# A change to a kernel

A Trainium2 kernel in raw Bass. Each change is traced through the code before it is run; then its result is given, and at the end why.

## The inputs

From the reference program:

~~~python
D_MODEL = 1024
BATCH = 1
SEQ = 256
DEPTH = 2
DEC_BATCH = 8
DEC_SEQ = 8
PAST_LEN = 256
PAGE_SIZE = 128
N_A_LAYERS = DEPTH // 2
N_B_LAYERS = DEPTH - N_A_LAYERS
A_HEADS = 8
A_DV = D_MODEL // A_HEADS
A_DK = A_DV // 2
A_HK = A_HEADS * A_DK
A_HV = A_HEADS * A_DV
A_PROJ = 2 * A_HK + 2 * A_HV + 2 * A_HEADS
MLSTM_CHUNK = 64
B_HEADS = 8
B_HD = D_MODEL // B_HEADS
B_HW = B_HEADS * B_HD
MOBA_BLOCK = 256
MOBA_TOPK = 3
PROMPT_Q_BLOCK = 16
D_FF = 2816
EPS = 1e-6
kernel_name = "yoco_mlstm_moba_macaron_step"
F32 = jnp.float32
_drawn_inputs = setup_inputs
def setup_inputs(seed: int = 0) -> dict:
    key = jax.random.key(seed)
    ks = jax.random.split(key, 24)
    n_pages = PAST_LEN // PAGE_SIZE
    n_pool = (DEC_BATCH * n_pages * 5) // 4
    nrm = jax.random.normal
    x_prompt = nrm(ks[0], (BATCH, SEQ, D_MODEL), F32)
    x_sample = nrm(ks[1], (DEC_BATCH, DEC_SEQ, D_MODEL), F32)
    state_c = 0.1 * nrm(ks[2], (N_A_LAYERS, DEC_BATCH, A_HEADS, A_DK, A_DV), F32)
    state_n = 0.1 * nrm(ks[3], (N_A_LAYERS, DEC_BATCH, A_HEADS, A_DK), F32)
    state_m = 0.5 * nrm(ks[4], (N_A_LAYERS, DEC_BATCH, A_HEADS), F32)
    cache_k = nrm(ks[5], (n_pool, PAGE_SIZE, B_HEADS, B_HD), F32)
    cache_v = nrm(ks[6], (n_pool, PAGE_SIZE, B_HEADS, B_HD), F32)
    page_table = jax.random.permutation(ks[7], n_pool)[:DEC_BATCH * n_pages].reshape(DEC_BATCH, n_pages).astype(jnp.int32)
    g_norm = 1.0 + 0.02 * nrm(ks[8], (DEPTH, 3, D_MODEL), F32)
    w_ffn_in = nrm(ks[9], (DEPTH, 2, D_MODEL, 2 * D_FF), F32) * D_MODEL ** -0.5
    w_ffn_out = nrm(ks[10], (DEPTH, 2, D_FF, D_MODEL), F32) * D_FF ** -0.5
    w_in_a = nrm(ks[11], (N_A_LAYERS, D_MODEL, A_PROJ), F32) * D_MODEL ** -0.5
    b_gate_a = jnp.concatenate([0.1 * nrm(ks[12], (N_A_LAYERS, A_HEADS), F32),
                                3.0 + 0.1 * nrm(ks[13], (N_A_LAYERS, A_HEADS), F32)], axis=-1)
    g_head_a = 1.0 + 0.02 * nrm(ks[14], (N_A_LAYERS, A_HV), F32)
    w_out_a = nrm(ks[15], (N_A_LAYERS, A_HV, D_MODEL), F32) * A_HV ** -0.5
    g_kv = 1.0 + 0.02 * nrm(ks[16], (D_MODEL,), F32)
    w_kv = nrm(ks[17], (D_MODEL, 2 * B_HW), F32) * D_MODEL ** -0.5
    w_q_b = nrm(ks[18], (N_B_LAYERS, D_MODEL, B_HW), F32) * D_MODEL ** -0.5
    w_out_b = nrm(ks[19], (N_B_LAYERS, B_HW, D_MODEL), F32) * B_HW ** -0.5
    g_final = 1.0 + 0.02 * nrm(ks[20], (D_MODEL,), F32)
    return {"x_prompt": x_prompt, "x_sample": x_sample, "state_c": state_c, "state_n": state_n,
            "state_m": state_m, "cache_k": cache_k, "cache_v": cache_v, "page_table": page_table,
            "g_norm": g_norm, "w_ffn_in": w_ffn_in, "w_ffn_out": w_ffn_out, "w_in_a": w_in_a,
            "b_gate_a": b_gate_a, "g_head_a": g_head_a, "w_out_a": w_out_a, "g_kv": g_kv,
            "w_kv": w_kv, "w_q_b": w_q_b, "w_out_b": w_out_b, "g_final": g_final}
def setup_inputs(seed=0):
    import zlib
    import numpy as np
    out = dict(_drawn_inputs(seed))
    spreads = {}
    factors = {'g_head_a': 5.491, 'g_kv': 8.074, 'g_final': 8.649}
    for name, (base, spread) in spreads.items():
        noise = np.random.default_rng([zlib.crc32(name.encode()), seed]).standard_normal(out[name].shape)
        drawn = base * np.exp(spread * noise) if base else spread * noise
        out[name] = __import__('jax').numpy.asarray(drawn.astype(out[name].dtype))
    for name, factor in factors.items():
        out[name] = (out[name] * factor).astype(out[name].dtype)
    return out
~~~

## The kernel

This version passes the check below. Parts that the changes do not touch are left out, as marked.

~~~python
from contextlib import ExitStack
import concourse.bass as bass
from concourse import mybir
D = 1024
KT = D // 128
TP, NB, TS = 256, 8, 8
NS = NB * TS
T = TP + NS
FF = 2816
FK = FF // 128
HALF = FK // 2
H = 8
DK, DV = 64, 128
HP = H // 2
PAST, PAGE = 256, 128
NPG = PAST // PAGE
EPS = 1e-6
BIG = 3e38
PAIR = 2 * KT * 128
# ... lines 20 to 27 stand in the diff
P_G, P_HEAD, P_BI, P_BF = 0, 64, 72, 73
P_COLS = 74
N_A0, N_A1, N_A2, N_KV, N_B0, N_B1, N_B2, N_FIN = range(8)
# ... lines 31 to 34 left out
        self.eng, self.sem, self.n = eng, sem, 0
# ... lines 36 to 39 left out
def trunk_program(nc, w_in, w_out, w_a, w_oa, w_kv, w_q, w_ob, w_gate, x_in, par_in, con_in, row_in,
# ... lines 41 to 46 left out
    with ctx:
        def sb(name, shape, dt=f32, where=ctx):
            return where.enter_context(nc.sbuf_tensor(name, shape, dt))
        def sem(name):
            return ctx.enter_context(nc.semaphore(name))
# ... lines 52 to 57 left out
        rms = sb("rms", [128, T])
# ... lines 59 to 66 left out
        v_tok = sb("v_tok", [128, 3, H, DV + 1])
        con = sb("con", [128, C_COLS])
        row_room = sb("row_room", [128, R_COLS])
        row = row_room[0:8, :]
        sel = sb("sel", [40, H, 128], f32r)
# ... lines 72 to 74 left out
        pages = sb("pages", [1, NB * NPG], i32)
        mhalf = sb("mhalf", [128, 3])
        with ExitStack() as ov:
            with ExitStack() as own:
                qT = sb("qT", [128, HP, T], f32, own)
# ... lines 80 to 86 stand in the diff
                fz = sb("fz", [8, T], f32, own)
                fa = sb("fa", [8, T], f32, own)
                cb = sb("cb", [8, T], f32, own)
                cm = sb("cm", [8, T], f32, own)
                neg = sb("neg", [8, 384], f32, own)
                neg_hl = sb("neg_hl", [40, 384], f32r, own)
                mt = sb("mt", [8, T], f32, own)
                tmp = sb("tmp", [8, T], f32, own)
                mo = sb("mo", [8, 1 + NB], f32, own)
                dmat = sb("dmat", [128, 448], f32, own)
                pmat = sb("pmat", [128, 512], f32, own)
# ... lines 98 to 100 left out
                cpn = sb("cpn", [2 * DK, DV], f32, own)
# ... lines 102 to 113 left out
            with ExitStack() as own:
# ... lines 115 to 118 left out
                ss = sb("ss", [128, 4, PAST + SLOT], f32, own)
# ... lines 120 to 122 left out
                sst = sb("sst", [128, 3, 4], f32, own)
        early_keys = [[page_k[:, 0:1024], page_k[:, 1024:2048]], [work[:, 1536:2560], row_room[:, 0:1024]]]
        npp = pmat[0:1, :]
# ... lines 126 to 131 stand in the diff
        s_n0 = sem("state_n_loaded")
        s_pg = sem("page_table_loaded")
        s_set = sem("small_constants_set")
# ... lines 135 to 137 left out
        unit_done = sem("unit_multiplied")
        h_free = sem("h_chunk_last_multiplied")
        kv_used = sem("cache_unit_used")
        CACHE, EARLY = 2 * NB, 2
        early_loaded = [sem(f"early_key_unit_loaded{i}") for i in range(EARLY)]
        pair_free = sem("pair_banks_evacuated")
# ... lines 144 to 163 left out
        cp_out_s = sem("prompt_state_stored")
# ... lines 165 to 177 left out
        o_even = sem("output_gate_even_chunk_multiplied")
        o_kept = sem("output_gate_chunk_kept")
# ... lines 180 to 182 left out
        tr_free = sem("transposes_evacuated")
        kt_tr = sem("keys_transposed")
        kw_done = sem("weighted_keys_done")
        zero_done = sem("zeros_set")
        sel_set = sem("selector_zeros_set")
# ... lines 188 to 194 stand in the diff
        qm_done = sem("head_queries_spread")
# ... lines 196 to 201 stand in the diff
        den_done = sem("head_denominators_read")
        ssq_h = sem("head_squares_done")
        s_in = sem("head_scale_in_done")
# ... lines 205 to 234 left out
        at = 0
# ... lines 236 to 247 left out
        P_A = FK
# ... lines 249 to 270 left out
        def _(sp):
# ... lines 272 to 280 left out
            def ffn(f):
                base = raw_of(U_FFN[f])
                for k in range(RAW):
# ... lines 284 to 287 left out
                    if f == 0 and k == 1:
                        sp.dma_start(con[:, :], con_in).then_inc(s_con, 16)
# ... lines 290 to 316 left out
            def page_of(c, j):
                at = NPG * (c % NB) + j
# ... lines 319 to 326 left out
            sp.wait_ge(unit_done, U_Q)
# ... lines 328 to 340 left out
            sp.wait_ge(cp_out_s, 16 * H // 2)
            sp.wait_ge(s_out, 16 * 5)
        @block.tensor
        def _(pe):
# ... lines 345 to 348 left out
            def chunk(out, s, c):
                for kt in range(KT):
                    mm = chunk_part(out, s, c, kt)
                return mm
# ... lines 353 to 356 left out
            def split_at_kt(count):
                return lambda kt: pe.wait_ge(hl_done, count + kt + 1)
            def pair_unit(n, p, n_at, p_at, h_wait=None, between=None, added=None, last_of_h=False):
# ... lines 360 to 362 left out
                elif p_at >= 2:
                    pe.wait_ge(pair_free, p - 1)
                b = 2 * (p_at % 2)
                if h_wait is None and not last_of_h:
                    chunk(bank[b][:, 0:T], n_at % 2, 0)
                    chunk(bank[b + 1][:, 0:T], n_at % 2, 1).then_inc(unit_done, 1)
                else:
                    for kt in range(KT):
                        if kt == KT - 1 and between:
                            between()
                        if h_wait:
                            h_wait(kt)
                        for c in range(2):
                            mm = chunk_part(bank[b + c][:, 0:T], n_at % 2, c, kt)
                        if last_of_h and kt < KT - 1:
                            mm.then_inc(h_free, 1)
                    mm.then_inc(unit_done, 1)
# ... lines 380 to 393 left out
            def ffn(f, h_wait, between, behind=None, turned=0):
# ... lines 395 to 403 left out
                def out_chunk(m, m_at, wait_hidden):
# ... lines 405 to 407 left out
                    for part in range(2):
                        pe.wait_ge(lo_done, m * 2 + (u + FK + part + 1))
                        s = (u + FK + part) % 2
                        for kt in range(HALF):
# ... lines 412 to 414 left out
                            mm = passes(out, w_hi[:, s, kt * 128:kt * 128 + 128],
                                        w_lo[:, s, kt * 128:kt * 128 + 128],
                                        f_hi[:, g, :], f_lo[:, g, :], g == 0, g == FK - 1)
                        mm.then_inc(unit_done, 1)
                if turned:
                    pe.wait_ge(tr_free, turned)
# ... lines 421 to 426 left out
            def turn_values(p, v_unit):
                pe.wait_ge(pair_free, p + 1)
                for c in range(2):
                    g = groups[0]
                    groups[0] += 1
                    if g >= 2:
                        pe.wait_ge(tr_free, g - 1)
                    for t in range(3):
                        w = 128 if t < 2 else NS
                        mm = pe.transpose(bank[4 + g % 2][0:w, t * 128:t * 128 + 128],
                                          v_st[:, v_unit % 2, c, t * 128:t * 128 + w], ident)
                    mm.then_inc(tr_done, 1)
            ffn(0, split_at_kt(0), lambda: total(0))
            def gates():
                total(1)
                pe.wait_ge(wgg_done, KT)
                for kt in range(KT):
                    mm = pe.matmul(bank[7][0:40, 0:T], wg[:, kt, :], x[:, kt, :],
                                   start=(kt == 0), stop=(kt == KT - 1))
                mm.then_inc(gates_mm, 1)
            def turn_rows():
# ... lines 448 to 452 left out
                for a in range(4):
                    at = TP + 2 * TS * a
                    mm = pe.matmul(bank[6][SLOT * a:SLOT * a + SLOT, 384:392], rows[:, at:at + SLOT],
                                   ident[:, 96:104], start=True, stop=True, skip_group_check=True)
                mm.then_inc(rows_t, 1)
                pe.wait_ge(ac_done, 2)
                for half in range(2):
                    mm = pe.matmul(bank[7][:, 0:32], row[:, R_HALF + 128 * half:R_HALF + 128 * half + 128],
                                   ac_rhs[:, half, :, :].rearrange("k a h -> k (a h)"),
                                   start=(half == 0), stop=(half == 1))
                mm.then_inc(acb_mm, 1)
            def turn_keys(t):
# ... lines 465 to 468 left out
                w = 128 if t < 2 else NS
                for hp in range(HP):
                    mm = pe.transpose(bank[6 + t % 2][0:w, hp * 128:hp * 128 + 128],
                                      kT[:, hp, t * 128:t * 128 + w], ident)
                mm.then_inc(kt_tr, 1)
# ... lines 474 to 501 stand in the diff
                pe.wait_ge(p_done, h + 1)
                pe.wait_ge(qm_done, 2 * h + 2)
                pe.wait_ge(c0_load[h % 2], 16 * (h // 2 + 1))
                if h == 0:
                    pe.wait_ge(kw_done, 3)
                    pe.wait_ge(pair_free, P_A + 8)
                else:
                    pe.wait_ge(ot_done, 3 * h)
                pe.matmul(o[:, 0:W], pmat[:, 0:128], v_tok[:, 0, h, :], start=True, stop=True)
                pe.matmul(o[:, W:2 * W], pmat[:, 128:256], v_tok[:, 0, h, :], start=True, stop=False)
                pe.matmul(o[:, W:2 * W], pmat[:, 256:384], v_tok[:, 1, h, :], start=False, stop=True)
                for a in range(4):
                    pe.matmul(o[SLOT * a:SLOT * a + SLOT, 2 * W:3 * W], qm[:, h % 2, a, :], c0[:, h % 2, a, :],
# ... lines 515 to 522 stand in the diff
                    for t in range(2):
                        for g in range(2):
# ... lines 525 to 538 stand in the diff
                    pe.wait_ge(z_done, h)
                for t in range(2):
                    pe.transpose(bank[3][:, t * 128:t * 128 + 128], ot[:, t, :], ident)
                pe.matmul(bank[3][:, TP:T], ot[:, 2, :], spread_ident, start=True, stop=True).then_inc(ot_tr, 1)
            units(U_A, P_A, 0, 1, h_wait=split_at_kt(KT), between=gates)
            pe.wait_ge(x_ready, KT)
            units(U_A, P_A, 1, 4)
            turn_values(P_A + 2, 0)
            units(U_A, P_A, 4, 5)
            turn_values(P_A + 3, 1)
            units(U_A, P_A, 5, 6)
            turn_values(P_A + 4, 2)
            turn_rows()
            units(U_A, P_A, 6, 7)
            turn_values(P_A + 5, 3)
            turn_keys(0)
# ... lines 555 to 567 stand in the diff
                    for t in range(2):
                        pe.matmul(bank[4][0:1, :], ones[:, 0:1], kw[:, t, :], start=(t == 0), stop=(t == 1))
                    pe.matmul(bank[5][0:8, 0:8], con[0:64, C_LAST:C_LAST + 8], cols[0:64, 2, 64:72],
# ... lines 571 to 573 left out
            def gated_at_kt(kt):
                if kt == 2:
                    head_turn(H - 1)
# ... lines 577 to 583 stand in the diff
            units(U_KV, P_KV, 0, 1, h_wait=split_at_kt(4 * KT), between=lambda: total(3))
            pe.wait_ge(x_ready, 3 * KT)
            for k in range(1, 8):
# ... lines 587 to 600 left out
            def prompt_turn(h):
# ... lines 602 to 604 left out
                for i in range(3):
                    mm = pe.transpose(bank[6][:, i * 128:i * 128 + 128],
                                      pp[:, h % 2, i * 128:i * 128 + 128], ident)
                mm.then_inc(pr_t, 1)
# ... lines 609 to 620 left out
            def cache_scores(b):
# ... lines 622 to 626 left out
                for g in range(2):
                    out = bank[2 * g + b // 4]
                    if b < EARLY:
                        for j in range(NPG):
                            for k in range(QB):
                                c = (QB * g + k) * 128
                                mm = pe.matmul(out[SLOT * k:SLOT * k + SLOT, j * PAGE:j * PAGE + PAGE],
                                               q_spread[:, QB * g + k, b // 4, own], early_keys[b][j][:, c:c + 128],
                                               start=False, stop=(b % 4 == 3), skip_group_check=True)
                    else:
                        keys = raw[:, raw_of_cache(b) % RAW, :].rearrange("p (j h k) -> p j h k", j=NPG, h=H)
                        for k in range(QB):
                            mm = pe.matmul(out[SLOT * k:SLOT * k + SLOT, 0:PAST], q_spread[:, QB * g + k, b // 4, own],
                                           keys[:, :, QB * g + k, :], start=False, stop=(b % 4 == 3),
                                           skip_group_check=True)
                mm.then_inc(kv_used, 1)
            def turn_probs(i):
# ... lines 644 to 648 left out
                pe.transpose(bank[r][0:w, 256:384], ss[:, r, PAST + SLOT - w:PAST + SLOT], ident).then_inc(sm_t, 1)
            def cache_outputs(b):
# ... lines 651 to 661 left out
                for g in range(2):
                    r = 2 * g + q
                    for pg in range(NPG):
                        for k in range(QB):
                            v = pg * 1024 + (QB * g + k) * 128
                            mm = pe.matmul(outs[g][SLOT * k:SLOT * k + SLOT, :],
                                           p_spread[:, pg, r, k, own], raw[:, raw_at % RAW, v:v + 128],
                                           start=False, stop=(b % 4 == 3 and pg == 1), skip_group_check=True)
                    if g == 0 and b == NB - 1:
                        mm.then_inc(sm_og, 1)
                mm.then_inc(kv_used, 1)
            def turn_early_outputs():
                pe.wait_ge(sm_oc, 2)
                for g in range(2):
                    mm = pe.transpose(bank[4][:, g * 128:g * 128 + 128], o_rows[:, 2 * g, :], ident)
                mm.then_inc(sm_ot, 1)
# ... lines 678 to 685 left out
            pe.wait_ge(pair_free, P_Q + 3)
            pe.wait_ge(x_ready, 4 * KT)
            prompt_scores(0)
            pe.wait_ge(pair_free, P_Q + 4)
# ... lines 690 to 718 left out
            def attended_at_kt(kt):
                pe.wait_ge(pr_lo, kt + 1)
                pe.wait_ge(sm_lo, kt // 4 + 2)
# ... lines 722 to 725 left out
        def _(sc):
# ... lines 727 to 730 left out
            def split_half(n, n_at, r_val, part):
                w = width(n_at) // 2
                if part == 0:
                    sc.wait_ge(loaded[raw_of(n_at) % RAW], r_val)
                    if n_at >= 2:
                        sc.wait_ge(unit_done, n - 1)
                sc.activation(w_hi[:, n_at % 2, part * w:part * w + w],
                              raw[:, raw_of(n_at) % RAW, part * w:part * w + w], ACT.Copy).then_inc(hi_done, 1)
# ... lines 739 to 760 left out
            def hidden(f, k, k_at):
# ... lines 762 to 767 left out
                sc.activation(dst, up[:, k_at % 2, :], ACT.Copy).then_inc(hid_hi, 1)
# ... lines 769 to 790 left out
            def first_post():
# ... lines 792 to 795 left out
                for i in range(2):
                    sc.activation(sel[32 * i:32 * i + 8, :, :],
                                  ident[0:8, 0:8].unsqueeze(2).to_broadcast([8, H, 128]), ACT.Copy).then_inc(sel_done, 1)
            ffn(0, 1, N_A1, first_post, 0)
            def copy_values(count):
                for c in range(2):
# ... lines 802 to 806 left out
                    sc.activation(v_tok[0:NS, 2, h, 0:DV], b[0:NS, 256:384], ACT.Copy).then_inc(tr_free, 1)
            def tanh(c):
                sc.wait_ge(o_kept, c + 1)
                sc.activation(og[:, c, :], og[:, c, :], ACT.Tanh, scale=0.5).then_inc(tanh_done, 1)
# ... lines 811 to 828 left out
            sc.activation(neg_hl[0:8, :], neg[:, :], ACT.Copy).then_inc(neg_hi, 1)
# ... lines 830 to 836 left out
            sc.activation(cols[:, 0:2, :], bank[6][:, 0:256].rearrange("p (t r) -> p t r", t=2), ACT.Copy
                          ).then_inc(cols_done, 1)
            sc.activation(cols[0:NS, 2, 0:96], bank[6][0:NS, 256:352], ACT.Copy)
            sc.activation(cols[:, 2, 96:104], bank[6][:, 384:392], ACT.Copy).then_inc(cols_done, 1)
            sc.wait_ge(acb_mm, 1)
            sc.activation(acb[:, :, :], bank[7][:, 0:32].rearrange("p (a h) -> p a h", a=4), ACT.Copy
                          ).then_inc(cols_done, 1)
            split_at(U_A + 8)
            copy_values(3)
            def decay(h):
                sc.wait_ge(d_done, h + 1)
# ... lines 848 to 857 stand in the diff
                                  accum_out=ssqh[:, t:t + 1]).then_inc(ssq_h, 1)
            def head_scale(h):
                sc.wait_ge(s_pow, h + 1)
                if h >= 1:
                    sc.wait_ge(ot_tr, h)
                for t in range(3):
                    sc.activation(ot[:, t, :], bank[6][:, t * (DV + 1):t * (DV + 1) + DV], ACT.Copy,
                                  scale=scl[:, t:t + 1]).then_inc(ot_done, 1)
            def z_split(h):
                sc.wait_ge(z_done, h + 1)
                sc.activation(h_hi[:, h, :], og[:, h, :], ACT.Copy).then_inc(hh_done, 1)
# ... lines 869 to 871 left out
            for h in range(H):
# ... lines 873 to 876 left out
                else:
                    sc.wait_ge(unit_done, U_OA)
# ... lines 879 to 893 left out
            def resplit(norm, n, x_last, stage):
                for m in range(KT):
                    if m < KT - 1:
                        sc.wait_ge(h_free, (KT - 1) * stage + m + 1)
                    else:
                        sc.wait_ge(unit_done, n + 1)
# ... lines 900 to 902 left out
            def after_oa():
# ... lines 904 to 910 left out
                sc.wait_ge(cp_out_s, 16 * H // 2)
# ... lines 912 to 938 left out
            def prompt_copy(h):
# ... lines 940 to 942 left out
                sc.activation(pt[:, h % 2, :], bank[6][:, 0:384], ACT.Copy).then_inc(pr_tc, 1)
            def prompt_hi(h):
                sc.wait_ge(pr_o, h + 1)
                sc.activation(h_hi[:, h, 0:TP], bank[7][:, 0:TP], ACT.Copy).then_inc(pr_hi, 1)
# ... lines 947 to 954 left out
            def early_hi():
                sc.wait_ge(sm_ot, 1)
                sc.activation(h_hi[:, :, TP:TP + SLOT], bank[4][:, 0:256].rearrange("p (h x) -> p h x", h=H),
                              ACT.Copy).then_inc(sm_hi, 1)
            def late_hi(g):
                sc.wait_ge(sm_ot, g + 2)
                sc.activation(h_hi[:, 4 * g:4 * g + 4, TP + SLOT:T],
                              bank[5 - g][:, 0:128].rearrange("p (h x) -> p h x", h=QB),
                              ACT.Copy).then_inc(sm_hi, 1)
            for h in range(H):
# ... lines 965 to 970 left out
                if h == 5:
                    sc.wait_ge(kv_used, NB + 4)
# ... lines 973 to 1001 left out
        def _(ve):
# ... lines 1003 to 1023 left out
            def rms_of(j):
                ve.wait_ge(root_done, j + 1)
                ve.reciprocal(rms[:, :], root[:, :]).then_inc(rms_done, 1)
                ve.wait_ge(rms_done, j + 1)
            def scaled(f, k, k_at, p):
                b = 2 * ((P_FFN[f] + k_at) % 2)
                ve.wait_ge(unit_done, k + (U_FFN[f] + 1))
                ve.tensor_tensor(gate[:, k_at % 2, :], bank[b][:, 0:T], rms[:, :], ALU.mult).then_inc(gate_ready, 1)
                ve.tensor_tensor(up[:, k_at % 2, :], bank[b + 1][:, 0:T], rms[:, :], ALU.mult).then_inc(pair_free, 1)
            def hidden(f, k, k_at):
                c = k + FK * f
                ve.wait_ge(pair_free, k + (P_FFN[f] + 1))
# ... lines 1036 to 1044 left out
            def add_out(f, m):
                ve.wait_ge(unit_done, U_FFN[f] + FK + 2 * m + 2)
                ve.scalar_tensor_tensor(out=x[:, m, :], in0=bank[4 + m % 2][:, 0:T], scalar=0.5,
                                        in1=x[:, m, :], op0=ALU.mult, op1=ALU.add).then_inc(x_ready, 1)
            def add_pair(u, p, k):
                ve.wait_ge(unit_done, u + k + 1)
# ... lines 1051 to 1088 left out
            def project(k):
                b = 2 * ((P_A + k) % 2)
                ve.wait_ge(unit_done, U_A + k + 1)
                for c in range(2):
                    src = bank[b + c][:, 0:T]
                    if k < 2:
                        ins = ve.scalar_tensor_tensor(out=kT[:, 2 * k + c, 0:T], in0=src,
                                                      scalar=DK ** -0.5, in1=rms[:, :],
                                                      op0=ALU.mult, op1=ALU.mult)
                    elif k < 6:
                        if k >= 4 and c == 0:
                            ve.wait_ge(tr_done, 2 * (k - 3))
                        ins = ve.tensor_tensor(v_st[:, k % 2, c, :], src, rms[:, :], ALU.mult)
                    else:
                        ins = ve.tensor_tensor(qT[:, 2 * (k - 6) + c, :], src, rms[:, :], ALU.mult)
                ins.then_inc(pair_free, 1)
            def keep_gate(c):
                if c % 2:
# ... lines 1107 to 1113 stand in the diff
            add_out(0, KT - 1)
            split_at(U_A + 1)
            h_lo_of(KT - 1, N_A1, 2 * KT)
# ... lines 1117 to 1119 left out
            chain.link(ve.tensor_tensor(g40[:, :], bank[7][0:40, 0:T], rms[0:40, :], ALU.mult))
            ve.tensor_scalar(tmp[:, :], g40[0:8, :], par[0:8, P_BI:P_BI + 1], None, ALU.add)
            chain.link(ve.tensor_scalar(fz[:, :], g40[32:40, :], par[32:40, P_BF:P_BF + 1], None, ALU.add))
            ve.scalar_tensor_tensor(out=fa[:, :], in0=fz[:, :], scalar=-1.0, in1=fz[:, :],
                                    op0=ALU.mult, op1=ALU.max).then_inc(abs_done, 1)
# ... lines 1125 to 1140 left out
            ve.tensor_tensor(mt[:, :], cb[:, :], cm[:, :], ALU.add).then_inc(mt_done, 1)
# ... lines 1142 to 1156 left out
            ve.tensor_tensor(neg_hl[32:40, :], neg[:, :], neg_hl[0:8, :].bitcast(f32), ALU.subtract).then_inc(neg_lo, 1)
# ... lines 1158 to 1167 left out
            def weigh_keys(t):
                w = 128 if t < 2 else NS
                ve.wait_ge(kt_tr, t + 1)
                ve.tensor_tensor(kw[0:w, t, :].rearrange("p (h d) -> p h d", h=H),
                                 bank[6 + t % 2][0:w, :].rearrange("p (h d) -> p h d", h=H),
                                 cols[0:w, t, 32:40].unsqueeze(2).to_broadcast([w, H, DK]), ALU.mult
                                 ).then_inc(kw_done, 1)
            ve.wait_ge(cols_done, 2)
            weigh_keys(0)
            weigh_keys(1)
# ... lines 1178 to 1184 stand in the diff
                        in1=con[:, C_CAP + o[0]:C_CAP + o[1]], op0=ALU.add, op1=ALU.min)
                ins.then_inc(d_done, 1)
            def spread_queries(h):
                hp, r = h // 2, slice(64 * (h % 2), 64 * (h % 2) + 64)
                for half in range(2):
                    ve.tensor_tensor(
                        qm[64 * half:64 * half + 64, h % 2, :, 8 * half:8 * half + 8],
                        qT[r, hp, TP:T].rearrange("p (a s t) -> p a s t", a=4, s=2)[:, :, half, :],
# ... lines 1193 to 1200 stand in the diff
                chain.link(ve.tensor_scalar(den[:, :].unsqueeze(2), o3[:, :, DV:DV + 1], -1.0, None, ALU.mult))
                ve.tensor_tensor(den[:, :].unsqueeze(2), den[:, :].unsqueeze(2),
                                 o3[:, :, DV:DV + 1], ALU.max).then_inc(den_done, 1)
            def variances(h):
                ve.wait_ge(den_done, h + 1)
                chain.link(ve.tensor_tensor(den[:, :].unsqueeze(2), den[:, :].unsqueeze(2),
                                            cols[:, :, 96 + h:97 + h], ALU.max))
                chain.link(ve.scalar_tensor_tensor(out=den[:, :], in0=den[:, :], scalar=EPS, in1=den[:, :],
                                                   op0=ALU.mult, op1=ALU.mult))
                ve.wait_ge(ssq_h, 3 * h + 3)
# ... lines 1211 to 1223 stand in the diff
                ve.scalar_tensor_tensor(out=og[:, h, :], in0=bank[3][:, 0:T],
                                        scalar=par[:, P_HEAD + h:P_HEAD + h + 1], in1=og[:, h, :],
                                        op0=ALU.mult, op1=ALU.mult).then_inc(z_done, 1)
            def z_split(h):
                ve.wait_ge(hh_done, 2 * KT + h + 1)
                ve.tensor_tensor(h_lo[:, h, :], og[:, h, :], h_hi[:, h, :].bitcast(f32), ALU.subtract
# ... lines 1230 to 1233 left out
            project(7)
            split_at(U_A + 9)
            keep_gate(0)
# ... lines 1237 to 1246 stand in the diff
                    for k, part in HALVES.get(h, ()):
                        split_half(U_A + k, U_A + k, part)
                    keep_gate(h + 1)
# ... lines 1250 to 1266 left out
            ve.tensor_tensor(nn[:, :, :], n0[:, :, :], bank[6][0:8, :].rearrange("p (h d) -> p h d", h=H),
                             ALU.add).then_inc(n_done, 1)
# ... lines 1269 to 1275 left out
            def after_oa():
# ... lines 1277 to 1284 left out
                ve.wait_ge(cp_out_s, 16 * H // 2)
            ffn(1, N_KV, 4 * KT, after_oa)
            def kv_post(k):
                b = 2 * ((P_KV + k) % 2)
                ve.wait_ge(unit_done, U_KV + k + 1)
# ... lines 1290 to 1294 left out
                ins.then_inc(pair_free, 1)
# ... lines 1296 to 1309 left out
            def q_post(k):
                b = 2 * ((P_Q + k) % 2)
                ve.wait_ge(unit_done, U_Q + k + 1)
# ... lines 1313 to 1316 left out
                ins.then_inc(pair_free, 1)
# ... lines 1318 to 1328 left out
            ve.wait_ge(pair_free, P_Q + 4)
# ... lines 1330 to 1334 left out
            def prompt_bias(h):
# ... lines 1336 to 1338 left out
                ve.scalar_tensor_tensor(out=pp[:, h % 2, :], in0=con[:, C_ND:C_ND + 384], scalar=SLOPE[h],
                                        in1=bank[5][:, 0:384], op0=ALU.mult, op1=ALU.add).then_inc(pr_b, 1)
# ... lines 1341 to 1372 left out
            def last_rows():
                ve.wait_ge(kv_used, 2 * NB)
# ... lines 1375 to 1377 left out
            def early_lo():
                ve.wait_ge(sm_hi, 1)
                ve.tensor_tensor(h_lo[:, :, TP:TP + SLOT], bank[4][:, 0:256].rearrange("p (h x) -> p h x", h=H),
                                 h_hi[:, :, TP:TP + SLOT].bitcast(f32), ALU.subtract).then_inc(sm_lo, 1)
            def late_lo(g):
                ve.wait_ge(sm_hi, g + 2)
                ve.tensor_tensor(h_lo[:, 4 * g:4 * g + 4, TP + SLOT:T],
                                 bank[5 - g][:, 0:128].rearrange("p (h x) -> p h x", h=QB),
                                 h_hi[:, 4 * g:4 * g + 4, TP + SLOT:T].bitcast(f32), ALU.subtract).then_inc(sm_lo, 1)
# ... lines 1387 to 1418 left out
            for m in range(KT):
                ve.scalar_tensor_tensor(out=x[:, m, :], in0=x[:, m, :],
                                        scalar=par[:, P_G + KT * N_FIN + m:P_G + KT * N_FIN + m + 1],
                                        in1=rms[:, :], op0=ALU.mult, op1=ALU.mult).then_inc(y_done, 1)
        @block.gpsimd
        def _(gp):
            def add_squares(j):
                for m in range(KT):
# ... lines 1427 to 1432 left out
                    else:
                        gp.wait_ge(sum_done, c)
                        gp.tensor_tensor(sqsum[:, :], sqsum[:, :], sq[:, m % 2, :], ALU.add).then_inc(sum_done, 1)
            gp.memset(sel[:, :, :].bitcast(f32), 0.0).then_inc(sel_set, 1)
            gp.memset(epsc[:, :], EPS).then_inc(s_set, 1)
            gp.memset(mhalf[:, :], -0.5).then_inc(s_set, 1)
            gp.memset(v_tok[:, :, :, DV:DV + 1], 1.0).then_inc(s_set, 1)
            gp.memset(v_tok[:, 2, :, 0:DV], 0.0).then_inc(s_set, 1)
# ... lines 1441 to 1443 left out
            gp.wait_ge(unit_done, U_A)
            gp.memset(neg_hl[:, :].bitcast(f32), 0.0)
            gp.memset(rows[:, T:T + 2 * TS], 1.0)
            gp.memset(rows[:, 0:T], 0.0).then_inc(zero_done, 1)
            gp.memset(kT[:, :, T:384], 0.0).then_inc(zero_done, 1)
            gp.memset(cols[:, 2, :], 1.0).then_inc(zero_done, 1)
            gp.memset(pmat[:, 448:512], 0.0)
            gp.memset(qm[:, :, :, :], 0.0).then_inc(zero_done, 1)
            gp.dma_start(n0[:, :, :].rearrange("b h d -> b (h d)"), n0_in).then_inc(s_n0, 16)
            for h in range(2):
                gp.dma_start(c0[:, h, :, :], c0_in[h]).then_inc(c0_load[h], 16)
            gp.wait_ge(mo_done, 2)
# ... lines 1456 to 1465 stand in the diff
            keys_of(1)
            for h in range(H):
                gp.wait_ge(s_in, h + 1)
                gp.tensor_tensor(scl[:, :], var[:, :], mhalf[:, :], ALU.pow).then_inc(s_pow, 1)
                if h % 2 == 0:
                    gp.wait_ge(cp_done, h // 2 + 1)
                    gp.dma_start(cp_out[h:h + 2].rearrange("h d v -> (h d) v"), cpn[:, :]).then_inc(cp_out_s, 16)
                gp.wait_ge(cn_done, h + 1)
# ... lines 1474 to 1482 left out
            gp.wait_ge(tr_free, 16)
            gp.dma_start(k_out, k_all[:, :, :]).then_inc(s_out, 16)
            gp.dma_start(v_out, v_tok[:, :, :, 0:DV]).then_inc(s_out, 16)
            add_squares(4)
            gp.wait_ge(unit_done, U_Q)
# ... lines 1488 to 1492 left out
def _constants():
    import numpy as np
    con = np.zeros((128, C_COLS), np.float32)
# ... lines 1496 to 1498 left out
    s, t = p, np.arange(256)[None, :]
    con[:, C_CAP:C_CAP + 256] = np.where(s <= t, 0.0, -BIG)
    con[:, C_CAP + 256:C_CAP + 384] = np.where(s <= t[:, :128], 0.0, -BIG)
    ts = np.arange(NS)[None, :]
    con[:, C_CAP + 384:C_CAP + 448] = np.where((p < NS) & (p // TS == ts // TS) & (p <= ts), 0.0, -BIG)
    masked = -1e30
    con[:, C_ND:C_ND + 128] = np.where(t[:, :128] <= p, t[:, :128] - p, masked)
    con[:, C_ND + 128:C_ND + 384] = np.where(t <= 128 + p, t - 128 - p, masked)
    con[:, C_NDS:C_NDS + 256] = t - (PAST + p % TS)
    tn, pn = t[:, :SLOT], p % SLOT
# ... lines 1509 to 1514 stand in the diff
    row[:, R_HALF + 192:R_HALF + 256] = 1.0
    starts = np.zeros(T, bool)
    starts[0] = True
    starts[TP::TS] = True
    row[:, R_MUL:R_MUL + T] = np.where(starts, 0.0, 1.0)
    row[:, R_NEG:R_NEG + T] = np.where(starts, -BIG, 0.0)
    row[:, R_DEL:R_DEL + 8] = np.eye(8)
    return con, row
def _pair_units(w, first, second):
    import numpy as np
# ... lines 1525 to 1533 left out
def kernel(**inputs):
# ... lines 1535 to 1555 left out
    con, row = _constants()
# ... lines 1557 to 1598 left out
    return tuple(np.ascontiguousarray(o) for o in out)
~~~

## The check

Each version is built for the chip and then run in the instruction-level simulator with its race detector on. The run must end, and the outputs must be finite and agree with the reference within bounds. A version can fail by a data race, a semaphore race, a deadlock, NaN or inf, wrong values, a read of memory that it has not written, or a refusal by the build. The simulator fills memory that was never written with NaN and refuses most reads of bytes that still belong to an earlier tile.

## Change 1, to the kernel above

~~~diff
--- before.py
+++ after.py
@@ -20,8 +20,8 @@
 OUTU = HALF * 128
 RAW = 4
 QKV_UNITS, O_UNITS = 8, 4
-C_ID, C_ONE, C_CAP, C_ND, C_NDS, C_BM, C_LAST, C_SL = 0, 128, 256, 704, 1088, 1376, 1384, 1392
-C_COLS = 1400
+C_ID, C_ONE, C_CAP, C_ND, C_NDS, C_BM, C_LAST, C_SL, C_B4 = 0, 128, 256, 704, 1088, 1376, 1384, 1392, 1400
+C_COLS = 1404
 QB, SLOT, RB = 4, 32, 160
 R_HALF, R_MUL, R_NEG, R_DEL, R_M0 = 0, 256, 576, 896, 904
 R_COLS = 1224
@@ -80,7 +80,7 @@
                 kT = sb("kT", [128, HP, 384], f32, own)
                 og = sb("og", [128, H, T], f32, own)
                 kw = sb("kw", [128, 3, H * DK], f32, own)
-                kwm = sb("kwm", [NS, 2, NB, DK], f32, own)
+                kwm = sb("kwm", [NS, 2, 4, DK], f32, own)
                 rows = sb("rows", [128, T + 2 * TS], f32, own)
                 cols = sb("cols", [128, 3, 128], f32, own)
                 g40 = sb("g40", [40, T], f32, own)
@@ -126,6 +126,8 @@
         ident, ones = con[:, C_ID:C_ID + 128], con[:, C_ONE:C_ONE + 128]
         spread_ident = ident.rearrange("p (a x) -> p a x", a=4)[:, :, 0:2 * TS]
         bank = [ctx.enter_context(nc.psum_tensor(f"bank{i}", [128, 512], f32)) for i in range(8)]
+        score_bank = (bank[5], bank[1])
+        state_part = [bank[7][:, 0:128], bank[7][:, 128:256], bank[2][:, 256:384], bank[2][:, 384:512]]
         s_par = sem("parameters_loaded")
         s_con = sem("constants_loaded")
         s_x = [sem(f"x_loaded{m}") for m in range(KT)]
@@ -188,7 +190,8 @@
         sel_done = sem("selector_made")
         neg_hi = sem("neg_hi_done")
         neg_lo = sem("neg_lo_done")
-        head_s = sem("head_scores_done")
+        head_s = sem("scores_of_two_heads_done")
+        head_n = sem("head_maxima_spread")
         d_done = sem("head_decay_done")
         w_done = sem("head_weights_done")
         p_done = sem("head_products_done")
@@ -196,6 +199,7 @@
         kwm_done = sem("head_keys_spread")
         c0_load = [sem("state_c_loaded0"), sem("state_c_loaded1")]
         head_o = sem("head_outputs_done")
+        head_st = sem("head_states_multiplied")
         cp_done = sem("prompt_state_copied")
         cn_done = sem("sample_state_done")
         cn_out = sem("sample_state_stored")
@@ -474,28 +478,36 @@
             def o_chunk(c):
                 u = U_A + QKV_UNITS + c // 2
                 pe.wait_ge(lo_done, u + 1)
-                if c < 2:
+                if c == 0:
                     pe.wait_ge(pair_free, P_A + QKV_UNITS - 1)
                 else:
-                    pe.wait_ge(o_kept, c - 1)
-                chunk(bank[c % 2][:, 0:T], u % 2, c % 2).then_inc(unit_done if c % 2 else o_even, 1)
-            def head_scores(h):
-                hp, r = h // 2, slice(64 * (h % 2), 64 * (h % 2) + 64)
+                    pe.wait_ge(o_kept, c)
+                chunk(bank[0][:, 0:T], u % 2, c % 2).then_inc(unit_done if c % 2 else o_even, 1)
+            def spread_maxima(h):
                 if h == 0:
-                    pe.wait_ge(pair_free, P_A + 7)
                     pe.wait_ge(tr_free, 8)
                     pe.wait_ge(sel_done, 2)
                     pe.wait_ge(neg_hi, 1)
                     pe.wait_ge(neg_lo, 1)
                 else:
+                    pe.wait_ge(qm_done, 2 * h)
+                pe.matmul(bank[4][:, 0:384], sel[:, h, :], neg_hl[:, :], start=True, stop=True).then_inc(head_n, 1)
+            def scores_of_two(h):
+                hp = h // 2
+                if h == 0:
+                    pe.wait_ge(pair_free, P_A + 7)
+                    pe.wait_ge(tr_free, 8)
+                else:
                     pe.wait_ge(pair_free, P_A + 8)
-                    pe.wait_ge(qm_done, 2 * h)
                     pe.wait_ge(p_done, h)
-                pe.matmul(bank[4][:, 0:384], sel[:, h, :], neg_hl[:, :], start=True, stop=True)
-                pe.matmul(bank[5][:, 0:256], kT[r, hp, 0:128], qT[r, hp, 0:256], start=True, stop=True)
-                pe.matmul(bank[5][:, 256:384], kT[r, hp, 128:256], qT[r, hp, 128:256], start=True, stop=True)
-                pe.matmul(bank[5][:, 384:448], kT[r, hp, 256:384], qT[r, hp, 256:320],
-                          start=True, stop=True).then_inc(head_s, 1)
+                for keys, queries, at in ((slice(0, 128), slice(0, 256), 0), (slice(128, 256), slice(128, 256), 256),
+                                          (slice(256, 384), slice(256, 320), 384)):
+                    w = queries.stop - queries.start
+                    for g in range(2):
+                        r = slice(64 * g, 64 * g + 64)
+                        mm = pe.matmul(score_bank[g][:, at:at + w], kT[r, hp, keys], qT[r, hp, queries],
+                                       start=True, stop=True)
+                mm.then_inc(head_s, 1)
             def head_outputs(h):
                 W = DV + 1
                 o = bank[6]
@@ -515,8 +527,11 @@
                               start=True, stop=False, skip_group_check=True)
                 for a in range(4):
                     at = 384 + 2 * TS * a
-                    pe.matmul(o[SLOT * a:SLOT * a + SLOT, 2 * W:3 * W], pmat[:, at:at + SLOT], v_tok[:, 2, h, :],
-                              start=False, stop=True, skip_group_check=True)
+                    mm = pe.matmul(o[SLOT * a:SLOT * a + SLOT, 2 * W:3 * W], pmat[:, at:at + SLOT], v_tok[:, 2, h, :],
+                                   start=False, stop=True, skip_group_check=True)
+                mm.then_inc(head_o, 1)
+                if h >= 1:
+                    pe.wait_ge(cn_done, h)
                 if h % 2 == 0:
                     if h >= 2:
                         pe.wait_ge(cp_done, h // 2)
@@ -525,14 +540,14 @@
                             pe.matmul(bank[2][64 * g:64 * g + 64, 0:DV], kw[:, t, (h + g) * 64:(h + g) * 64 + 64],
                                       v_tok[:, t, h + g, 0:DV], start=(t == 0), stop=(t == 1),
                                       skip_group_check=True)
+            def sample_states(h):
                 pe.wait_ge(kwm_done, h + 1)
-                if h >= 1:
-                    pe.wait_ge(cn_done, h)
-                for a in range(4):
-                    mm = pe.matmul(bank[7][:, a * 128:a * 128 + 128],
-                                   kwm[:, h % 2, 2 * a:2 * a + 2, :].rearrange("t b d -> t (b d)"),
-                                   v_tok[0:64, 2, h, 0:DV], start=True, stop=True)
-                mm.then_inc(head_o, 1)
+                for a in range(2):
+                    for g in range(2):
+                        r = slice(32 * g, 32 * g + 32)
+                        mm = pe.matmul(state_part[2 * g + a], kwm[r, h % 2, 2 * a:2 * a + 2, :].rearrange("t b d -> t (b d)"),
+                                       v_tok[r, 2, h, 0:DV], start=True, stop=True)
+                mm.then_inc(head_st, 1)
             def head_turn(h):
                 pe.wait_ge(ot_done, 3 * h + 3)
                 if h >= 1:
@@ -555,13 +570,18 @@
             turn_keys(1)
             def first_scores():
                 turn_keys(2)
-                head_scores(0)
+                spread_maxima(0)
+                scores_of_two(0)
             units(U_A, P_A, 7, 8, h_wait=lambda kt: first_scores() if kt == KT // 2 else None)
             o_chunk(0)
             for h in range(H):
                 head_outputs(h)
                 if h + 1 < H:
-                    head_scores(h + 1)
+                    spread_maxima(h + 1)
+                sample_states(h)
+                if h + 1 < H:
+                    if h % 2:
+                        scores_of_two(h + 1)
                     o_chunk(h + 1)
                 else:
                     pe.wait_ge(p_done, H)
@@ -577,7 +597,9 @@
                     pe.matmul(bank[6][0:8, :], con[0:64, C_BM:C_BM + 8], kw[0:64, 2, :],
                               start=True, stop=True).then_inc(n_mm, 1)
                 pe.wait_ge(hl_done, 2 * KT + kt + 1)
-            pe.wait_ge(cp_done, H // 2)
+                if kt == KT - 1:
+                    pe.wait_ge(cn_done, H)
+                    pe.wait_ge(cp_done, H // 2)
             units_to_x(U_OA, P_OA, KT, 0, 4, gated_at_kt)
             pe.wait_ge(n_done, 2)
             ffn(1, split_at_kt(3 * KT), None, lambda: total(2))
@@ -848,10 +870,6 @@
                 sc.activation(dmat[:, :], dmat[:, :], ACT.Exp).then_inc(w_done, 1)
             def head_squares(h):
                 sc.wait_ge(head_o, h + 1)
-                if h % 2 == 0:
-                    if h >= 2:
-                        sc.wait_ge(cp_out_s, 16 * (h // 2))
-                    sc.activation(cpn[:, :], bank[2][:, 0:DV], ACT.Copy).then_inc(cp_done, 1)
                 sc.wait_ge(den_done, h + 1)
                 for t in range(3):
                     sc.activation(junk[:, t, :], bank[6][:, t * (DV + 1):t * (DV + 1) + DV], ACT.Square,
@@ -1107,7 +1125,7 @@
                     ve.wait_ge(unit_done, U_A + QKV_UNITS + c // 2 + 1)
                 else:
                     ve.wait_ge(o_even, c // 2 + 1)
-                ve.tensor_tensor(og[:, c, :], bank[c % 2][:, 0:T], rms[:, :], ALU.mult).then_inc(o_kept, 1)
+                ve.tensor_tensor(og[:, c, :], bank[0][:, 0:T], rms[:, :], ALU.mult).then_inc(o_kept, 1)
             def gate_half(c):
                 ve.wait_ge(tanh_done, c + 1)
                 ve.tensor_scalar(og[:, c, :], og[:, c, :], 0.5, 0.5, ALU.mult, ALU.add).then_inc(og_done, 1)
@@ -1178,7 +1196,7 @@
             split_at(U_A + 8)
             weigh_keys(2)
             def decay(h):
-                ve.wait_ge(head_s, h + 1)
+                ve.wait_ge(head_n, h + 1)
                 for t, (o, i) in enumerate((((0, 256), 0), ((256, 384), 128), ((384, 448), 256))):
                     ins = ve.scalar_tensor_tensor(
                         out=dmat[:, o[0]:o[1]], in0=bank[4][:, i:i + o[1] - o[0]], scalar=cols[:, t, h:h + 1],
@@ -1193,8 +1211,9 @@
                         bank[4][r, T:384].rearrange("p (a s t) -> p a s t", a=4, s=2)[:, :, half, :],
                         ALU.mult).then_inc(qm_done, 1)
             def weights(h):
+                ve.wait_ge(head_s, h // 2 + 1)
                 ve.wait_ge(w_done, h + 1)
-                ve.tensor_tensor(pmat[:, 0:448], bank[5][:, 0:448], dmat[:, :], ALU.mult).then_inc(p_done, 1)
+                ve.tensor_tensor(pmat[:, 0:448], score_bank[h % 2][:, 0:448], dmat[:, :], ALU.mult).then_inc(p_done, 1)
             def denominators(h):
                 o3 = bank[6][:, 0:3 * (DV + 1)].rearrange("p (t d) -> p t d", t=3)
                 ve.wait_ge(head_o, h + 1)
@@ -1211,13 +1230,18 @@
                 ve.scalar_tensor_tensor(out=var[:, :], in0=ssqh[:, :], scalar=1.0 / DV, in1=den[:, :],
                                         op0=ALU.mult, op1=ALU.add).then_inc(s_in, 1)
             def states(h):
+                ve.wait_ge(head_st, h + 1)
                 if h >= 1:
                     ve.wait_ge(cn_out, 16 * h)
                 for a in range(4):
                     ins = ve.scalar_tensor_tensor(
                         out=cn[:, a, :], in0=c0[:, h % 2, a, 0:DV], scalar=acb[:, a, h:h + 1],
-                        in1=bank[7][:, a * 128:a * 128 + 128], op0=ALU.mult, op1=ALU.add)
+                        in1=state_part[a], op0=ALU.mult, op1=ALU.add)
                 ins.then_inc(cn_done, 1)
+                if h % 2 == 0:
+                    if h >= 2:
+                        ve.wait_ge(cp_out_s, 16 * (h // 2))
+                    ve.tensor_copy(cpn[:, :], bank[2][:, 0:DV]).then_inc(cp_done, 1)
             def gated(h):
                 ve.wait_ge(ot_tr, h + 1)
                 ve.wait_ge(og_done, h + 1)
@@ -1237,10 +1261,9 @@
             gate_half(0)
             for h in range(H):
                 denominators(h)
+                variances(h)
                 if h + 1 < H:
                     decay(h + 1)
-                variances(h)
-                if h + 1 < H:
                     spread_queries(h + 1)
                     weights(h + 1)
                     states(h)
@@ -1456,10 +1479,10 @@
             gp.dma_start(m_out, mo[:, :]).then_inc(s_out, 16)
             def keys_of(h):
                 if h >= 2:
-                    gp.wait_ge(head_o, h - 1)
+                    gp.wait_ge(head_st, h - 1)
                 gp.tensor_tensor(kwm[:, h % 2, :, :],
-                                 kw[0:NS, 2, h * DK:h * DK + DK].unsqueeze(1).to_broadcast([NS, NB, DK]),
-                                 con[0:NS, C_BM:C_BM + NB].unsqueeze(2).to_broadcast([NS, NB, DK]), ALU.mult
+                                 kw[0:NS, 2, h * DK:h * DK + DK].unsqueeze(1).to_broadcast([NS, 4, DK]),
+                                 con[0:NS, C_B4:C_B4 + 4].unsqueeze(2).to_broadcast([NS, 4, DK]), ALU.mult
                                  ).then_inc(kwm_done, 1)
             gp.wait_ge(kw_done, 3)
             keys_of(0)
@@ -1509,6 +1532,7 @@
     con[:, C_NDS + 256:C_NDS + 256 + SLOT] = np.where((pn // TS == tn // TS) & (tn <= pn), tn - pn, masked)
     con[:, C_SL:C_SL + 2] = np.array(slopes()).reshape(2, QB).T[np.arange(128) // SLOT]
     con[:, C_BM:C_BM + 8] = p // TS == np.arange(8)[None, :]
+    con[:, C_B4:C_B4 + 4] = p % 32 // TS == np.arange(4)[None, :]
     con[:, C_LAST:C_LAST + 8] = p == np.arange(8)[None, :] * TS + TS - 1
     row = np.zeros((8, R_COLS), np.float32)
     row[:, R_HALF:R_HALF + 64] = 1.0
~~~

### Trace

1. The hunks, in order.
 - Constants: `C_B4` at 1400, `C_COLS` 1404.
 - `kwm` shrinks from `[NS, 2, NB, DK]` to `[NS, 2, 4, DK]`.
 - `score_bank = (bank[5], bank[1])`; `state_part` is two slices of bank 7 and two of bank 2, columns 256:512.
 - Semaphores: `head_s` now counts pairs of heads; `head_n` and `head_st` are new.
 - `o_chunk`: always bank 0, waits `o_kept >= c`.
 - `head_scores` splits into `spread_maxima` (bank 4) and `scores_of_two` (banks 5 and 1).
 - `head_outputs`: `head_o` moves to the last output matmul; the `cn_done` wait moves up.
 - `sample_states`: 32-row matmuls into banks 7 and 2.
 - PE loop order; the `cn_done`/`cp_done` waits move into `gated_at_kt`.
 - ACT loses the `cpn` copy; VectorE gains it in `states`. `keep_gate`, `decay` and `weights` follow the new names; `variances` moves before `decay`.
 - `keys_of` uses `C_B4` and `head_st`; `_constants` fills the mask.

2. Are the sample states the same numbers? For `g`, `a`, `r` is rows 32g to 32g+31, which are sequences 4g to 4g+3. The mask `p % 32 // TS == j` picks sequence 4g+j, and `2 * a:2 * a + 2` picks 4g+2a and 4g+2a+1. The target is `state_part[2 * g + a]`, the old index of that pair. For g=1, a=0 this is sequences 4 and 5, part 2. The values match. Four mask columns are filled before use, in the constants that `s_con` already covers. `kwm` loses 2 KiB per partition and `con` gains 16 bytes.

3. Do the row tiles collide? The Trainium skill's PSUM page forbids different row tiles in one bank at the same time. In `sample_states`, g=0 (rows 0-31) goes only to bank 7 and g=1 (rows 32-63) only to bank 2. In `scores_of_two`, rows 0-63 go to bank 5 and rows 64-127 to bank 1. Both operands of each matmul start on the same partition, 0, 32 or 64. No two row tiles share a bank here.

4. Do start flags destroy a partial sum in bank 2? The prompt-state group runs t=0 with start and t=1 without, on two 64-partition halves, and ends before `sample_states` begins. The later `start=True` clears bits and leaves the data in columns 0:128. Closed: the sums are complete by then.

5. Are the score banks free? Bank 1 last held pair P_A+6 = 28 (b = 0, banks 0 and 1). `pe.wait_ge(pair_free, P_A + 7)` requires 29 releases, so pair 28 has been read. Pair 29 is in banks 2 and 3. `scores_of_two(2)` waits `p_done >= 2`, so `weights(0)` and `weights(1)` have read banks 5 and 1. `weights(2)` waits `head_s >= 2`, and `weights(7)` waits `head_s >= 4`; the PE posts at h = 0, 2, 4, 6, so four posts match.

6. Bank 4: `spread_maxima(1)` waits `qm_done >= 2`, both halves of `spread_queries(0)`, the last bank 4 reads for that head. `decay(1)` waits `head_n >= 2`. Bank 0: `o_chunk(1)` waits `o_kept >= 1`; `o_chunk(7)` waits 7. Each chunk follows the read of the previous one.

7. Can the new order deadlock? At h=0 VectorE waits `head_o` 1, `ssq_h` 3, `head_n` 2, `head_s` 1, `head_st` 1. The PE issues `head_outputs(0)`, `spread_maxima(1)` and `sample_states(0)` without needing `states(0)`. `head_outputs(1)` needs `p_done` 2 and `cn_done` 1, both from VectorE's trip 0. At h=1 `decay(2)` needs `head_n` 3 and `weights(2)` needs `head_s` 2, both posted in PE trip 1 before anything needing `states(1)`. `states(2)` waits `cp_out_s >= 16`, from GpSimd trip 0 after `cp_done` 1. No cycle is seen in the printed lines.

8. `variances` earlier: it needs `ssq_h` 3h+3, from ACT after `den_done`, posted by `denominators(h)`. `var` for head 1 is rewritten only after `ssq_h` 6, which needs `head_o` 2, thus `ot_done` 3, thus `s_pow` 1: GpSimd has read the old `var`.

9. Is every bank 2 reader ordered with the next bank 2 writer? VectorE's `states(h)` reads parts 2 and 3, posts `ins.then_inc(cn_done, 1)`, and only after that, for even h, runs `ve.tensor_copy(cpn[:, :], bank[2][:, 0:DV]).then_inc(cp_done, 1)`. For even heads the PE waits both: at h=2 `cn_done >= 2` and `cp_done >= 1`. For odd heads the `cp_done` wait lies inside `if h % 2 == 0:` and is skipped. Previously an odd head wrote nothing in bank 2; now `sample_states` writes columns 256:512 there for every head.

10. Head 1, with numbers. VectorE trip 0 ends `weights(1)` (`p_done` 2), then `states(0)` posts `cn_done` 1, then the copy starts. The PE in `head_outputs(1)` passes at `cn_done >= 1`, issues `spread_maxima(2)` (needs `qm_done >= 4`, posted before `states(0)`), then `sample_states(1)` with `kwm_done >= 2`. GpSimd's `keys_of(1)` stands before its head loop. The g=1 matmul then writes `bank[2][:, 256:384]`.

11. Could another wait carry the copy's completion? `ot_done >= 3` comes from `head_scale(0)`, which needs `s_pow` 1; GpSimd posts that before its `cp_done` wait in the same trip. `o_chunk(1)` needs `o_kept` 1, from before VectorE's loop. `p_done` 2 and `qm_done` 4 precede `states(0)`. None orders the copy.

12. Do disjoint columns excuse it? The read is columns 0:128 and the write 256:512, so no bytes overlap and the values could survive. The Trainium skill's PSUM page says a TensorE write and a VectorE read collide on the same bank and quadrant even at different columns, and that guarding is by bank. Both touch all four quadrants. Only the time of `spread_maxima(2)` and the bank 7 matmul separates them, and no semaphore. At h=3 the copy also sits behind `cp_out_s >= 16`, after `cn_done` 3 is already posted.

13. The remaining place: `gated_at_kt` waits at `kt == KT - 1`, while kt=0 already writes the pair's banks. If `P_OA` is P_A+8 = 30, these are banks 0 and 1, which hold neither the states nor the prompt state. The definition of `P_OA` and some waits there are left out, so no finding rests on it.

14. Weighing: arithmetic, tiling and counts hold. One fault stands: for odd heads the PE's write into bank 2 is unordered with VectorE's `cpn` copy out of the same bank, first at head 1. The missing order exists on every schedule; an actual overlap depends on timing. The forecast is a race report for a PSUM bank conflict on bank 2.

Verdict before the run: it fails with a data race (chance of passing: 27 in 100).

### Result

The version failed with a data race.

~~~text
PsumBankConflict: PSUM bank conflict (core 0): PE WRITE(bank2) and the earlier DVE READ(bank2) both use PSUM bank 2, partitions 0-31, and nothing orders them: the earlier instruction is DVE instruction #281 and engine PE is only synchronized with DVE instructions through #280.
Prior Instruction I-7846 : DVE TensorCopy out=[dt.float32@cpn_set:[[128, 128], [1, 128]]] in=[dt.float32@bank2_set:[[512, 128], [1, 128]]]  update:S[prompt_state_copied]++1
Current Instruction I-2252 :  PE Matmult out=[dt.float32@bank2_set+256:[[512, 128], [1, 128]]] in=[dt.float32@v_tok_set+101265:[[3096, 32], [1, 128]], dt.float32@kwm_set+16640:[[512, 32], [1, 128]]] start_tensor_calc=True stop_tensor_calc=True tile_size=(32, 128) tile_position=(32, 0) 
~~~

## Trying a fix

Steps 9 to 11 found this fault. DVE instruction #281 is the `cpn` copy posting `prompt_state_copied`; #280 is the last read of `states(0)`, posting `cn_done`. The PE matmul at tile position (32, 0) is the g=1 write of `sample_states(1)`. It needs a `cp_done` wait for odd heads.

~~~diff
--- before.py
+++ after.py
@@ -543,4 +543,6 @@
             def sample_states(h):
                 pe.wait_ge(kwm_done, h + 1)
+                if h % 2:
+                    pe.wait_ge(cp_done, h // 2 + 1)
                 for a in range(2):
                     for g in range(2):
~~~

At heads 1, 3, 5 and 7 the PE now waits for `cp_done` 1, 2, 3 and 4, posted by `states` of heads 0, 2, 4 and 6. Each copy needs only `sample_states` of its own even head and an earlier store, so no cycle arises. Even heads already wait in `head_outputs`. The counts and the space stay as they are. What remains is a second fault in left-out lines, such as the guard of bank 0 before `units_to_x`. Chance of passing: 79 in 100.

The patched version passed the check.

The patched version passed, without a run on a chip, and is a cure: each odd head's writes into bank 2 now follow the copy's completion. It gives up the overlap of that copy with the first g=0 matmul, which writes only bank 7. "Each copy needs only" is too narrow: `states` also runs `ve.wait_ge(cn_out, 16 * h)` first for h ≥ 1, and head 0 needs no store. No other printed place needs mending.

## Why change 1 failed

The rule is in the Trainium skill's PSUM page: guard PSUM by bank and quadrant, not by address. Before the change, odd heads wrote their states only in bank 7, and each later prompt-state write in bank 2 waited for `cp_done`. On a chip an actual overlap raises `PSUM_COLLISION` and can corrupt the read, even at disjoint columns; whether it overlaps there was not run.

The trace in hindsight. The forecast was right, and steps 9 and 10 decided it. Step 1 is wrong in one detail: only the `cp_done` wait moves into `gated_at_kt`, while `pe.wait_ge(cn_done, H)` is new there. The recounts hold: pair 28 uses banks 0 and 1, `kwm` shrinks by 2 KiB per partition, and `head_s` gets four posts.

Step 12's doubt about disjoint columns is settled for the checker: columns 256:384 against 0:128 are reported. Step 13 rested on left-out lines and claimed nothing. The deadlock and count checks in steps 5 to 7 are supported by the patched version, which adds only a wait. Step 3's row-tile separation also stands in it; its timing on a chip was not run.

To carry over. When a change gives a PSUM bank a second user in other columns, or moves a bank's reader behind an earlier completion post, check for every loop parity that each write by another engine that shares a quadrant of the bank is ordered after that last read, directly or through another wait. A semaphore posted before the read does not give that order.
